# A change to a kernel

A Trainium2 kernel in Tile for eight cores. Each change is traced through the code before it is run; then its result is given, and at the end why.

## The inputs

From the reference program:

~~~python
D_MODEL = 1024
BATCH = 1
SEQ = 512
DEPTH = 1
N_HEADS = 8
HEAD_DIM = 64
ATTN_WIDTH = N_HEADS * HEAD_DIM
IDX_HEADS = 4
IDX_DIM = 64
TOPK_MAX = 256
Q_BLOCK = 128
POOL_WINDOWS = (2, 4, 8, 16)
POOL_GROUPS = 4
POOL_GROUP_DIM = 128
POOL_WIDTH = POOL_GROUPS * POOL_GROUP_DIM
D_FF = 2816
CONV_WIDTH = 3
EPS = 1e-6
N_MOD = 6
IN_SIZES = (ATTN_WIDTH, ATTN_WIDTH, ATTN_WIDTH,
            IDX_HEADS * IDX_DIM, IDX_DIM, IDX_HEADS,
            POOL_WIDTH,
            D_MODEL, D_MODEL)
IN_TOTAL = sum(IN_SIZES)
kernel_name = "hybrid_dsa_pool_convffn_block"
_drawn_inputs = setup_float32
def setup_float32(seed: int = 0) -> dict:
    key = jax.random.key(0)
    ks = jax.random.split(key, 20)
    f = jnp.float32
    D = D_MODEL
    nrm = lambda k, shape, fan: jax.random.normal(k, shape, f) * (fan ** -0.5)
    return {
        "x": jax.random.normal(ks[0], (BATCH, SEQ, D), f),
        "c": jax.random.normal(ks[1], (BATCH, D), f),
        "w_ada": nrm(ks[2], (DEPTH, D, N_MOD * D), D) * 0.5,
        "b_ada": jax.random.normal(ks[3], (DEPTH, N_MOD * D), f) * 0.02,
        "norm1_g": 1.0 + 0.05 * jax.random.normal(ks[4], (DEPTH, D), f),
        "w_in": nrm(ks[5], (DEPTH, D, IN_TOTAL), D),
        "q_norm_g": 1.0 + 0.05 * jax.random.normal(ks[6], (DEPTH, HEAD_DIM), f),
        "k_norm_g": 1.0 + 0.05 * jax.random.normal(ks[7], (DEPTH, HEAD_DIM), f),
        "w_attn_br": nrm(ks[8], (DEPTH, ATTN_WIDTH, D), ATTN_WIDTH),
        "w_pool_grp": nrm(ks[9], (DEPTH, POOL_GROUPS, POOL_GROUP_DIM, POOL_GROUP_DIM), POOL_GROUP_DIM),
        "pool_scale": 1.0 + 0.1 * jax.random.normal(ks[10], (DEPTH, POOL_WIDTH), f),
        "w_pool_br": nrm(ks[11], (DEPTH, POOL_WIDTH, D), POOL_WIDTH),
        "w_out": nrm(ks[12], (DEPTH, D, D), D),
        "norm2_g": 1.0 + 0.05 * jax.random.normal(ks[13], (DEPTH, D), f),
        "w_up": nrm(ks[14], (DEPTH, D, 2 * D_FF), D),
        "conv_w": nrm(ks[15], (DEPTH, CONV_WIDTH, 2 * D_FF), CONV_WIDTH),
        "conv_b": jax.random.normal(ks[16], (DEPTH, 2 * D_FF), f) * 0.02,
        "w_down": nrm(ks[17], (DEPTH, D_FF, D), D_FF),
    }
def setup_float32(seed=0):
    import zlib
    import numpy as np
    out = dict(_drawn_inputs(seed))
    spreads = {}
    factors = {'norm1_g': 3.005,
     'q_norm_g': 8.0,
     'k_norm_g': 8.0,
     'pool_scale': 3.569,
     'norm2_g': 3.736,
     'conv_b': 8.0}
    for name, (base, spread) in spreads.items():
        noise = np.random.default_rng([zlib.crc32(name.encode()), seed]).standard_normal(out[name].shape)
        drawn = base * np.exp(spread * noise) if base else spread * noise
        out[name] = __import__('jax').numpy.asarray(drawn.astype(out[name].dtype))
    for name, factor in factors.items():
        out[name] = (out[name] * factor).astype(out[name].dtype)
    return out
def setup_inputs():
    return {k: jnp.asarray(v).astype(jnp.bfloat16) for k, v in setup_float32(0).items()}
~~~

## The kernel

This version passes the check below. Parts that the changes do not touch are left out, as marked.

~~~python
import ml_dtypes
import numpy as np
import concourse.bass as bass
import concourse.tile as tile
from concourse import mybir
BF = mybir.dt.bfloat16
F32 = mybir.dt.float32
A = mybir.AluOpType
AF = mybir.ActivationFunctionType
X = mybir.AxisListType.X
ALL = ("core_a", "core_b", "hbm")
NEG = -1e30
# ... lines 13 to 15 left out
def input_shard_spec():
    return {
        "x": (None, ALL, None),
        "c": (None, ALL),
        "w_ada": (None, ALL, None),
        "w_attn_br": (None, None, ALL),
        "w_pool_br": (None, None, ALL),
    }
def _constants():
    eye = np.eye(128, dtype=np.float32)
    p = np.arange(128)
    ident = np.concatenate([eye, eye[:, :64] + eye[:, 64:]], 1)
    negi = np.where(eye[:, :64] + eye[:, 64:] > 0, NEG, 0.0)
    base = np.concatenate([ident, negi], 1)
    band = np.zeros((8, 128, 272), np.float32)
    for r in range(8):
        w = 2 << (r // 2)
        s, t = p[:, None], p[None, :]
        inside = (t >= s) & (t - s < w)
        band[r, :, 0:128] = inside / np.minimum(t + 1, w) - eye
        band[r, :, 128:256] = inside / w - eye
        e = np.arange(16)[None, :]
        band[r, :, 256:272] = (e + 128 - s < w) / w
    key = np.arange(512)
    causal = np.zeros((8, 64, 1024), np.float32)
    for r in range(8):
        late = key[None, :] > (64 * r + np.arange(64))[:, None]
        causal[r, :, 0:512] = np.where(late, MASKED, 0.0)
        causal[r, :, 512:1024] = late
    aug = np.zeros((8, 2, 1024), np.float32)
    for r in range(8):
        aug[r, :, 0:512] = 2.0 ** -(r + 1)
        aug[r, 0, 512:1024] = key // 8 * 8
        aug[r, 1, 512:1024] = key % 8
    bf = ml_dtypes.bfloat16
    return base.astype(bf), band.astype(bf), causal.astype(bf), aug.astype(bf), np.tile(ident[:, 128:192], (1, 2)).astype(np.float32)
def kernel(tc: tile.TileContext, ins: dict, outs: list) -> None:
    nc = tc.nc
    V, S, T, P = nc.vector, nc.scalar, nc.tensor, nc.gpsimd
    out = outs[0]
# ... lines 56 to 62 stand in the diff
        def bank(i, name, shape=(128, 512), dt=F32):
# ... lines 64 to 147 stand in the diff
        kiT = sbt([128, 8, 2, 64], BF, "kiT")
        pooled = sbt([64, 8, 512], BF, "pooled")
        mk = sbt([64, 8, 512], BF, "mk")
        oall = sbt([128, 8, 256], BF, "oall")
# ... lines 152 to 170 stand in the diff
            V.tensor_copy(scp[:, 0:1], sc32[:])
# ... lines 172 to 189 stand in the diff
            mhalf = sbt([128, 8], F32, "mhalf")
            V.memset(mhalf[:], -0.5)
            ms = sbt([64, 1], F32, "ms")
            V.tensor_scalar(out=ms[:], in0=ss[:], scalar1=1.0 / 1024, scalar2=EPS, op0=A.mult, op1=A.add)
            rstd = sbt([64, 1], F32, "rstd")
            P.tensor_tensor(out=rstd[:], in0=ms[:], in1=mhalf[0:64, 0:1], op=A.pow)
            dg = sbt([64, 2, 64], BF, "dg")
            V.tensor_scalar(out=dg[:, 0, :], in0=ident[0:64, 0:64], scalar1=rstd[:], scalar2=None, op0=A.mult)
# ... lines 198 to 203 stand in the diff
                    T.matmul(
                        psx[:, 64 * k : 64 * k + 64],
                        lhsT=xo[:, 128 * k : 128 * k + 128],
                        rhs=dg[:, h, :],
# ... lines 208 to 263 stand in the diff
                V.tensor_tensor(out=qb[rs, 1, :, rs], in0=psi[rs, 0:2, :], in1=qb[rs, 0, :, rs], op=A.subtract)
            wp = sbt([128, 2], F32, "wp")
# ... lines 266 to 283 stand in the diff
                src = pss if i == 0 else work
                V.max(m8[:, i, :], src[:])
                V.match_replace(work[:], m8[:, i, :], src[:], TAKEN)
            mask = sbt([64, 512], BF, "mask")
            V.scalar_tensor_tensor(
                out=mask[:], in0=work[:], scalar=TAKEN, in1=causal[:, 512:1024], op0=A.is_gt, op1=A.max
            )
            psq = [bank((0, 1)[j], f"psq{j}") for j in range(2)]
            for i in range(4):
                dst = psq[i // 2][:, 256 * (i % 2) : 256 * (i % 2) + 256]
                for k in range(8):
                    T.matmul(
                        dst, lhsT=hT[:, k, 2 * i : 2 * i + 2, :].rearrange("p r t -> p (r t)"), rhs=wq[:, k, :],
                        start=k == 0, stop=k == 7,
                    )
            ssq = sbt([128, 4, 2], F32, "ssq")
            vu = sbt([128, 4, 128], BF, "vu")
            qk = sbt([128, 4, 128], BF, "qk")
            for i in range(4):
                for j in range(2):
                    o = 256 * (i % 2) + 64 * j
# ... lines 305 to 314 stand in the diff
                op0=A.mult, op1=A.add,
# ... lines 316 to 328 stand in the diff
                    psp[:, 128 * i : 128 * i + 128], lhsT=vu[:, i, 64:128],
                    rhs=band[:, 0:128] if i == 0 else band[:, 128:256], start=True, stop=i == 0,
                )
                if i:
                    T.matmul(
                        psp[:, 128 * i : 128 * i + 16], lhsT=vu[:, i - 1, 64:128], rhs=band[:, 256:272],
                        start=False, stop=True,
# ... lines 336 to 342 stand in the diff
            pst = bank(2, "pst", (64, 2, 512), BF)
            for j in range(2):
                for i in range(4):
# ... lines 346 to 351 stand in the diff
                for k in range(8):
                    T.matmul(
                        psg[:], lhsT=wg[:, k, 128 * j : 128 * j + 128], rhs=hT[:, k, :, :],
                        start=k == 0, stop=k == 7,
                    )
                S.activation(tg[:, j, :], psg[:], AF.Tanh, scale=0.5)
            psgt = bank(3, "psgt", (128, 4, 128), BF)
            for g in range(4):
                T.transpose(psgt[:, g, :], wgrp[:, g, :], ident)
            wgT = sbt([128, 4, 128], BF, "wgT")
# ... lines 362 to 371 stand in the diff
                for r in range(4):
                    g, h = (4 * b + r) // 2, r % 2
                    T.matmul(
# ... lines 375 to 401 stand in the diff
                for h in range(2):
                    for k in range(4):
                        T.matmul(
                            psgr[64 * h : 64 * h + 64, 128 * k : 128 * k + 128],
                            lhsT=gb[:, j, 4 * h + k : 4 * h + k + 1].to_broadcast([128, 64]),
# ... lines 407 to 422 stand in the diff
            rinv = sbt([128, 4], F32, "rinv")
# ... lines 424 to 458 stand in the diff
                        psy[:], lhsT=wbr[64 * h : 64 * h + 64, r, :], rhs=oall[64 * h : 64 * h + 64, r, :],
                        start=r == 0, stop=r == 7,
                    )
                cs = slice(256 * h, 256 * h + 256)
                V.scalar_tensor_tensor(
# ... lines 464 to 470 stand in the diff
                    T.matmul(
# ... lines 472 to 496 stand in the diff
                    T.matmul(
                        psh[:, k, :], lhsT=x1b[64 * h : 64 * h + 64, 128 * k : 128 * k + 128],
                        rhs=dg2[64 * h : 64 * h + 64, :], start=True, stop=True,
                    )
                for k in range(4):
                    kk = 4 * h + k
                    if k % 2:
                        V.tensor_scalar(
                            out=h2[:, kk, :], in0=psh[:, k, :], scalar1=a2[:, kk : kk + 1],
                            scalar2=b2[:, kk : kk + 1], op0=A.mult, op1=A.add,
                        )
                    else:
                        S.activation(
# ... lines 510 to 516 stand in the diff
                psu[jh] = bank(b, f"psu{jh[0]}{jh[1]}")
            def up(jh, half):
                j, h = jh
                n = 128 if j < 2 else 96
                c0 = 352 * h + 128 * j
                for k in range(4):
                    kk = 4 * half + k
                    T.matmul(
# ... lines 525 to 561 stand in the diff
                        T.matmul(
                            psd[64 * h : 64 * h + 64, :], lhsT=actA[j][0:n, r, :],
# ... lines 564 to 574 stand in the diff
~~~

## The check

Each version is built for the chip and then run in the instruction-level simulator with its race detector on. The run must end, and the outputs must be finite and agree with the reference within bounds. A version can fail by a data race, a semaphore race, a deadlock, NaN or inf, wrong values, a read of memory that it has not written, or a refusal by the build. The simulator fills memory that was never written with NaN and refuses most reads of bytes that still belong to an earlier tile. Tile gives a tile its slot at its first write; tiles of one tag take their slots in the order in which the code first writes them, while other ready work may be reordered; a deadlock over slots is found when the kernel is built.

## Change 1, to the kernel above

~~~diff
--- before.py
+++ after.py
@@ -56,7 +56,6 @@
     base_d, band_d, causal_d, aug_d, i2f_d = [
         nc.inline_tensor(a, name=n) for a, n in zip(_constants(), ("cbase", "cband", "ccausal", "caug", "ci2f"))
     ]
-    pid = nc.sync.partition_id()
     with tc.sbuf_pool(name="sb", bufs=1) as sb, tc.psum_pool(name="ps", bufs=1) as pp:
         def sbt(shape, dt, name, tag=None):
             return sb.tile(shape, dt, name=name, tag=tag or name)
@@ -64,84 +63,79 @@
             return pp.tile(list(shape), dt, name=name, tag=f"bank{i}")
         def load(dst, src):
             nc.sync.dma_start(out=dst, in_=src)
-        xo = sbt([64, 1024], BF, "xo")
-        load(xo[:], ins["x"][0])
         ct = sbt([128, 1], BF, "ct")
-        load(ct[:], ins["c"].rearrange("o p -> p o"))
+        S.dma_start(out=ct[:], in_=ins["c"].rearrange("o p -> p o"))
         wa = sbt([128, 6144], BF, "wa")
         wad = ins["w_ada"][0]
         load(wa[:, 0:2048], wad[:, 0:2048])
+        xo = sbt([64, 1024], BF, "xo")
+        S.dma_start(out=xo[:], in_=ins["x"][0])
         cb = sbt([128, 256], BF, "cb")
         load(cb[:], base_d[:, :])
         ident, i2, negi = cb[:, 0:128], cb[:, 128:192], cb[:, 192:256]
-        vec = sbt([128, 128], BF, "vec")
-        V.memset(vec[:], 0.0)
+        veca = sbt([56, 128], BF, "veca")
         def rows(name):
             return ins[name].rearrange("o (k p) -> (o k) p", p=128)
-        load(vec[0:8, :], rows("norm1_g"))
-        load(vec[16:64, :], rows("b_ada"))
+        S.dma_start(out=veca[0:8, :], in_=rows("norm1_g"))
+        S.dma_start(out=veca[8:56, :], in_=rows("b_ada"))
         w_in = ins["w_in"][0].rearrange("(k p) n -> p k n", p=128)
-        widx = sbt([128, 8, 388], BF, "widx")
-        load(widx[:, :, 0:320], w_in[:, :, 1536:1856])
-        load(widx[:, :, 320:388], w_in[:, :, 1792:1860])
-        load(vec[8:16, :], rows("norm2_g"))
-        load(vec[64:68, :], rows("pool_scale"))
-        cwd = ins["conv_w"][0].rearrange("j (h n) -> j h n", h=2)
-        cbd = ins["conv_b"].rearrange("o (h n) -> o h n", h=2)
-        for h in range(2):
-            load(vec[68 + 2 * h : 70 + 2 * h, :], cbd[0, h, bass.ds(pid * 352, 256)].rearrange("(t p) -> t p", p=128))
-            load(vec[72 + h : 73 + h, 0:96], cbd[0:1, h, bass.ds(pid * 352 + 256, 96)])
-            for j in range(3):
-                q = 74 + 6 * j
-                load(
-                    vec[q + 2 * h : q + 2 * h + 2, :],
-                    cwd[j, h, bass.ds(pid * 352, 256)].rearrange("(t p) -> t p", p=128),
-                )
-                load(vec[q + 4 + h : q + 5 + h, 0:96], cwd[j : j + 1, h, bass.ds(pid * 352 + 256, 96)])
+        widx = sbt([128, 8, 324], BF, "widx")
+        load(widx[:], w_in[:, :, 1536:1860])
+        pid = nc.sync.partition_id()
+        causal = sbt([64, 1024], BF, "causal")
+        load(causal[:], causal_d[bass.ds(pid, 1), :, :].rearrange("o p f -> (o p) f"))
         i2f = sbt([128, 128], F32, "i2f")
         load(i2f[:], i2f_d[:, :])
-        causal = sbt([64, 1024], BF, "causal")
-        load(causal[:], causal_d[bass.ds(pid, 1), :, :].rearrange("o p f -> (o p) f"))
+        wq = sbt([128, 8, 256], BF, "wq")
+        for i, off in enumerate((0, 512, 1024, 1860)):
+            load(wq[:, :, 64 * i : 64 * i + 64], w_in[:, :, bass.ds(pid * 64 + off, 64)])
         gqk = sbt([64, 2], BF, "gqk")
         load(gqk[:, 0:1], ins["q_norm_g"].rearrange("o p -> p o"))
         load(gqk[:, 1:2], ins["k_norm_g"].rearrange("o p -> p o"))
-        wq = sbt([128, 8, 256], BF, "wq")
-        for i, off in enumerate((0, 512, 1024, 1860)):
-            load(wq[:, :, 64 * i : 64 * i + 64], w_in[:, :, bass.ds(pid * 64 + off, 64)])
-        wg = sbt([128, 8, 256], BF, "wg")
-        for i, off in enumerate((2372, 3396)):
-            load(wg[:, :, 128 * i : 128 * i + 128], w_in[:, :, bass.ds(pid * 128 + off, 128)])
-        band = sbt([128, 272], BF, "band")
-        load(band[:], band_d[bass.ds(pid, 1), :, :].rearrange("o p f -> (o p) f"))
         qT = sbt([66, 512], BF, "qT")
         kT = sbt([66, 512], BF, "kT")
         aug = aug_d[bass.ds(pid, 1), :, :].rearrange("o p f -> (o p) f")
         load(qT[64:66, :], aug[:, 0:512])
         load(kT[64:66, :], aug[:, 512:1024])
+        band = sbt([128, 272], BF, "band")
+        load(band[:], band_d[bass.ds(pid, 1), :, :].rearrange("o p f -> (o p) f"))
+        wg = sbt([128, 8, 256], BF, "wg")
+        vecb = sbt([12, 128], BF, "vecb")
+        cvv = sbt([8, 352], BF, "cvv")
         wgrp = sbt([128, 4, 128], BF, "wgrp")
-        load(wgrp[:], ins["w_pool_grp"][0].rearrange("g c d -> c g d"))
         wpb = sbt([128, 4, 128], BF, "wpb")
-        load(wpb[:], ins["w_pool_br"][0].rearrange("(g d) n -> d g n", d=128))
-        load(wa[:, 2048:6144], wad[:, 2048:6144])
         wbr = sbt([128, 8, 128], BF, "wbr")
-        for h in range(2):
-            load(wbr[64 * h : 64 * h + 64, :, :], ins["w_attn_br"][0].rearrange("(r d) n -> d r n", d=64))
+        xh = sbt([128, 512], BF, "xh")
+        wup = sbt([128, 8, 704], BF, "wup")
         wout = sbt([128, 8, 1024], BF, "wout")
-        load(wout[:], ins["w_out"][0].rearrange("(k p) n -> p k n", p=128))
-        xh = sbt([128, 512], BF, "xh")
-        for h in range(2):
-            load(xh[64 * h : 64 * h + 64, :], ins["x"][0, :, 512 * h : 512 * h + 512])
-        wup = sbt([128, 8, 704], BF, "wup")
-        w_up = ins["w_up"][0].rearrange("(k p) n -> p k n", p=128)
-        for h in range(2):
-            load(wup[:, :, 352 * h : 352 * h + 352], w_up[:, :, bass.ds(pid * 352 + 2816 * h, 352)])
         w_down = ins["w_down"][0].rearrange("(r q) n -> q r n", r=8)
-        def load_down(j):
+        wd = [sbt([128, 8, 1024], BF, f"wd{j}") for j in range(2)]
+        def gate(dst):
+            P.memset(dst, 0.0)
+        def load_branches():
+            load(vecb[0:8, :], rows("norm2_g"))
+            load(vecb[8:12, :], rows("pool_scale"))
+            load(cvv[0:2, :], ins["conv_b"].rearrange("o (h n) -> (o h) n", h=2)[:, bass.ds(pid * 352, 352)])
+            cwd = ins["conv_w"][0].rearrange("j (h n) -> j h n", h=2)
+            for j in range(3):
+                load(cvv[2 + 2 * j : 4 + 2 * j, :], cwd[j, :, bass.ds(pid * 352, 352)])
+            for i, off in enumerate((2372, 3396)):
+                load(wg[:, :, 128 * i : 128 * i + 128], w_in[:, :, bass.ds(pid * 128 + off, 128)])
+            load(wgrp[:], ins["w_pool_grp"][0].rearrange("g c d -> c g d"))
+            load(wpb[:], ins["w_pool_br"][0].rearrange("(g d) n -> d g n", d=128))
+            load(wa[:, 2048:6144], wad[:, 2048:6144])
+            for h in range(2):
+                load(wbr[64 * h : 64 * h + 64, :, :], ins["w_attn_br"][0].rearrange("(r d) n -> d r n", d=64))
+            for h in range(2):
+                load(xh[64 * h : 64 * h + 64, :], ins["x"][0, :, 512 * h : 512 * h + 512])
+            w_up = ins["w_up"][0].rearrange("(k p) n -> p k n", p=128)
+            for h in range(2):
+                load(wup[:, :, 352 * h : 352 * h + 352], w_up[:, :, bass.ds(pid * 352 + 2816 * h, 352)])
+            load(wout[:], ins["w_out"][0].rearrange("(k p) n -> p k n", p=128))
+        def load_down(j, parts):
             n = 128 if j < 2 else 96
-            t = sbt([128, 8, 1024], BF, f"wd{j}", tag="wout" if j == 2 else None)
-            load(t[0:n, :, :], w_down[128 * j : 128 * j + n, :, :])
-            return t
-        wd = [load_down(0), load_down(1)]
+            for c in parts:
+                load(wd[j][0:n, 2 * c : 2 * c + 2, :], w_down[128 * j : 128 * j + n, 2 * c : 2 * c + 2, :])
         mg1 = sbt([128, 8, 16], F32, "mg1")
         mg2 = sbt([128, 8, 32], F32, "mg2")
         hT = sbt([128, 8, 8, 64], BF, "hT")
@@ -152,19 +146,32 @@
         mT = sbt([128, 8, 64], BF, "mT")
         h2T = [sbt([128, 8, 256], BF, f"h2T{i}") for i in range(2)]
         actA = [sbt([128, 8, 64], BF, f"actA{j}") for j in range(3)]
-        fall = sbt([128, 8, 512], BF, "fall")
-        shared = [mg1, mg2, hT, kiT, pooled, mk, oall, mT, *h2T, *actA, fall]
+        fall = [sbt([128, 8, 256], BF, f"fall{j}") for j in range(2)]
+        shared = [mg1, mg2, hT, kiT, pooled, mk, oall, mT, *h2T, *actA, *fall]
         G = [list(range(8))]
-        with tc.collective(replica_groups=G, shared_outs=[t[:] for t in shared], sems=14) as cc:
+        with tc.collective(replica_groups=G, shared_outs=[t[:] for t in shared], sems=17) as cc:
             sems = list(cc.sems)
-            def gather(dst, src, pattern="R p f -> S p R f"):
+            warm_count = [0]
+            zero = sbt([128, 512], BF, "zero")
+            P.memset(zero[:], 0.0)
+            def warm(b, n):
+                warm_count[0] += 1
+                t = bank(b, f"warm{warm_count[0]}")
+                for _ in range(n):
+                    T.matmul(t[:], lhsT=zero[:, 0:128], rhs=zero[:], start=True, stop=True)
+            def send(dst, src, pattern="R p f -> S p R f"):
                 s = sems.pop(0)
-                inc = cc.remote_dma_broadcast_einops(dst, src, remote_sem=s, repeat=pattern)
+                return dst, s, cc.remote_dma_broadcast_einops(dst, src, remote_sem=s, repeat=pattern)
+            def send_all(dst, src):
+                s = sems.pop(0)
+                return dst, s, cc.remote_dma_broadcast_einops(dst, src, remote_sem=s, rearrange="R p S f -> S p R f")
+            def recv(handle):
+                dst, s, inc = handle
                 cc.wait_inc(s, inc, acquire=[dst])
-            def alltoall(dst, src):
-                s = sems.pop(0)
-                inc = cc.remote_dma_broadcast_einops(dst, src, remote_sem=s, rearrange="R p S f -> S p R f")
-                cc.wait_inc(s, inc, acquire=[dst])
+            tiny = sbt([128, 1], F32, "tiny")
+            V.memset(tiny[:], 0.0)
+            S.activation(tiny[:], tiny[:], AF.Silu)
+            warm(7, 14)
             sc32 = sbt([128, 1], F32, "sc32")
             S.activation(sc32[:], ct[:], AF.Silu)
             scp = sbt([128, 2], BF, "scp")
@@ -172,18 +179,17 @@
             V.tensor_tensor(out=scp[:, 1:2], in0=sc32[:], in1=scp[:, 0:1], op=A.subtract)
             def mod_partials(ps, first, n):
                 for t in range(n):
-                    T.matmul(
-                        ps[:, 2 * t : 2 * t + 2],
-                        lhsT=wa[:, 128 * (first + t) : 128 * (first + t) + 128],
-                        rhs=scp[:],
-                        start=True,
-                        stop=True,
-                    )
-            psm = bank(0, "psm", (128, 32))
+                    for h in range(2):
+                        T.matmul(
+                            ps[:, t : t + 1], lhsT=wa[:, 128 * (first + t) : 128 * (first + t) + 128],
+                            rhs=scp[:, h : h + 1], start=h == 0, stop=h == 1,
+                        )
+            psm = bank(0, "psm", (128, 16))
             mod_partials(psm, 0, 16)
             mp1 = sbt([128, 16], F32, "mp1")
-            V.tensor_reduce(out=mp1[:], in_=psm[:].rearrange("p (t h) -> p t h", h=2), op=A.add, axis=X)
-            gather(mg1[:], mp1[:])
+            V.tensor_copy(mp1[:], psm[:])
+            x_mg1 = send(mg1[:], mp1[:])
+            recv(x_mg1)
             junk = sbt([128, 1024], BF, "junk")
             ss = sbt([64, 1], F32, "ss")
             S.activation(junk[0:64, :], xo[:], AF.Square, accum_out=ss[:])
@@ -198,6 +204,10 @@
             V.scalar_tensor_tensor(
                 out=dg[:, 1, :], in0=ident[0:64, 0:64], scalar=rstd[:], in1=dg[:, 0, :], op0=A.mult, op1=A.subtract
             )
+            psv = bank(2, "psv", (128, 56), BF)
+            T.transpose(psv[:], veca[:], ident[0:56, 0:56])
+            vt = sbt([128, 56], F32, "vt")
+            S.copy(vt[:], psv[:])
             psx = bank(1, "psx")
             for k in range(8):
                 for h in range(2):
@@ -208,56 +218,66 @@
                         start=h == 0,
                         stop=h == 1,
                     )
-            psv = bank(2, "psv", (128, 128), BF)
-            T.transpose(psv[:], vec[:], ident)
-            vt = sbt([128, 128], F32, "vt")
-            V.tensor_copy(vt[:], psv[:])
+            warm(7, 10)
             mod1 = sbt([128, 16], F32, "mod1")
             V.tensor_reduce(out=mod1[:], in_=mg1[:].rearrange("p r t -> p t r"), op=A.add, axis=X)
-            V.tensor_tensor(out=mod1[:], in0=mod1[:], in1=vt[:, 16:32], op=A.add)
+            V.tensor_tensor(out=mod1[:], in0=mod1[:], in1=vt[:, 8:24], op=A.add)
             a1 = sbt([128, 8], F32, "a1")
             V.scalar_tensor_tensor(
                 out=a1[:], in0=mod1[:, 8:16], scalar=1.0, in1=vt[:, 0:8], op0=A.add, op1=A.mult
             )
-            h32 = sbt([128, 512], F32, "h32")
-            for k in range(8):
-                sl = slice(64 * k, 64 * k + 64)
-                if k % 2 == 0:
-                    V.tensor_scalar(
-                        out=h32[:, sl], in0=psx[:, sl], scalar1=a1[:, k : k + 1], scalar2=mod1[:, k : k + 1],
-                        op0=A.mult, op1=A.add,
-                    )
-                else:
-                    S.activation(
-                        h32[:, sl], psx[:, sl], AF.Identity, scale=a1[:, k : k + 1], bias=mod1[:, k : k + 1]
-                    )
-            hhi = sbt([128, 512], BF, "hhi")
-            hlo = sbt([128, 512], BF, "hlo")
-            S.copy(hhi[:], h32[:])
-            V.tensor_tensor(out=hlo[:], in0=h32[:], in1=hhi[:], op=A.subtract)
-            gather(hT[:], hhi[:].rearrange("p (k t) -> p k t", k=8), "R p k t -> S p k R t")
-            psi = bank(2, "psi", (128, 3, 64))
+            h32 = [sbt([128, 256], F32, f"h32{i}") for i in range(2)]
+            hhi = [sbt([128, 256], BF, f"hhi{i}") for i in range(2)]
+            hlo = [sbt([128, 256], BF, f"hlo{i}") for i in range(2)]
+            for i in range(2):
+                for j in range(4):
+                    k = 4 * i + j
+                    dst, src = h32[i][:, 64 * j : 64 * j + 64], psx[:, 64 * k : 64 * k + 64]
+                    if j < 2 + i:
+                        V.tensor_scalar(
+                            out=dst, in0=src, scalar1=a1[:, k : k + 1], scalar2=mod1[:, k : k + 1],
+                            op0=A.mult, op1=A.add,
+                        )
+                    else:
+                        S.activation(dst, src, AF.Identity, scale=a1[:, k : k + 1], bias=mod1[:, k : k + 1])
+                S.copy(hhi[i][:], h32[i][:])
+            for i in range(2):
+                V.tensor_tensor(out=hlo[i][:], in0=h32[i][:], in1=hhi[i][:], op=A.subtract)
+            parts = [(src, k) for src in (hhi, hlo) for k in range(8)]
+            def rows_of(src, k):
+                return src[k // 4][:, 64 * (k % 4) : 64 * (k % 4) + 64]
+            psk = bank(2, "psk", (128, 64))
+            for n, (src, k) in enumerate(parts):
+                for g in range(2):
+                    T.matmul(
+                        psk[64 * g : 64 * g + 64, :], lhsT=widx[:, k, 256:320], rhs=rows_of(src, k),
+                        start=n == 0, stop=n == 15,
+                    )
+            kp = sbt([128, 2, 64], BF, "kp")
+            S.copy(kp[:, 0, :], psk[:])
+            V.tensor_tensor(out=kp[:, 1, :], in0=psk[:], in1=kp[:, 0, :], op=A.subtract)
+            x_ki = send(kiT[:].rearrange("p r h t -> p r (h t)"), kp[:].rearrange("p h t -> p (h t)"))
+            x_h = [
+                send(hT[:, 4 * i : 4 * i + 4, :, :], hhi[i][:].rearrange("p (k t) -> p k t", k=4), "R p k t -> S p k R t")
+                for i in range(2)
+            ]
+            psi = bank(0, "psi", (128, 2, 64))
             psw = bank(3, "psw", (128, 4))
-            for m in (2, 0, 1):
-                for k in range(8):
-                    for h, src in enumerate((hhi, hlo)):
-                        T.matmul(
-                            psi[:, m, :], lhsT=widx[:, k, 128 * m : 128 * m + 128], rhs=src[:, 64 * k : 64 * k + 64],
-                            start=(k == 0 and h == 0), stop=(k == 7 and h == 1),
-                        )
-            for g in range(2):
-                for k in range(8):
-                    for h, src in enumerate((hhi, hlo)):
-                        T.matmul(
-                            psw[64 * g : 64 * g + 64, :], lhsT=src[:, 64 * k : 64 * k + 64],
-                            rhs=widx[:, k, 384:388], start=(k == 0 and h == 0), stop=(k == 7 and h == 1),
-                        )
-            kp = sbt([128, 2, 64], BF, "kp")
-            S.copy(kp[:, 0, :], psi[:, 2, :])
-            V.tensor_tensor(out=kp[:, 1, :], in0=psi[:, 2, :], in1=kp[:, 0, :], op=A.subtract)
-            gather(kiT[:].rearrange("p r h t -> p r (h t)"), kp[:].rearrange("p h t -> p (h t)"))
+            for m in range(2):
+                for n, (src, k) in enumerate(parts):
+                    T.matmul(
+                        psi[:, m, :], lhsT=widx[:, k, 128 * m : 128 * m + 128], rhs=rows_of(src, k),
+                        start=n == 0, stop=n == 15,
+                    )
+            for n, (src, k) in enumerate(parts):
+                for g in range(2):
+                    T.matmul(
+                        psw[64 * g : 64 * g + 64, :], lhsT=rows_of(src, k), rhs=widx[:, k, 320:324],
+                        start=n == 0, stop=n == 15,
+                    )
+            warm(7, 4)
             qb = sbt([128, 2, 2, 128], BF, "qb")
-            V.memset(qb[:], 0.0)
+            P.memset(qb[:], 0.0)
             for g in range(2):
                 rs = slice(64 * g, 64 * g + 64)
                 S.copy(qb[rs, 0, :, rs], psi[rs, 0:2, :])
@@ -266,18 +286,24 @@
             for g in range(2):
                 rs = slice(64 * g, 64 * g + 64)
                 V.tensor_copy(wp[rs, :], psw[rs, :].rearrange("p (j g) -> p j g", g=2)[:, :, g])
+            recv(x_ki)
+            for x in x_h:
+                recv(x)
+            gate(vecb[0:1, 0:1])
+            load_branches()
             psl = [bank(4 + j, f"psl{j}") for j in range(2)]
-            for j in range(2):
+            for j in (1, 0):
                 for n, (qh, kh) in enumerate(((0, 0), (1, 0), (0, 1))):
                     T.matmul(psl[j][:], lhsT=qb[:, qh, j, :], rhs=kiT[:, :, kh, :], start=n == 0, stop=n == 2)
             s0 = sbt([128, 512], F32, "s0")
             r1 = sbt([128, 512], F32, "r1")
+            S.activation(r1[:], psl[1][:], AF.Relu)
             V.tensor_scalar(out=s0[:], in0=psl[0][:], scalar1=0.0, scalar2=wp[:, 0:1], op0=A.max, op1=A.mult)
-            S.activation(r1[:], psl[1][:], AF.Relu)
             V.scalar_tensor_tensor(out=s0[:], in0=r1[:], scalar=wp[:, 1:2], in1=s0[:], op0=A.mult, op1=A.add)
+            warm(7, 3)
             pss = bank(6, "pss", (64, 512))
-            T.matmul(pss[:], lhsT=i2f[:, 0:64], rhs=s0[:], start=True, stop=False)
-            T.matmul(pss[:], lhsT=ident[0:64, 0:64], rhs=causal[:, 0:512], start=False, stop=True)
+            T.matmul(pss[:], lhsT=ident[0:64, 0:64], rhs=causal[:, 0:512], start=True, stop=False)
+            T.matmul(pss[:], lhsT=i2f[:, 0:64], rhs=s0[:], start=False, stop=True)
             work = sbt([64, 512], F32, "work")
             m8 = sbt([64, 16, 8], F32, "m8")
             for i in range(16):
@@ -305,10 +331,11 @@
                     S.activation(
                         junk[:, 0:64], psq[i // 2][:, o : o + 64], AF.Square, accum_out=ssq[:, i, j : j + 1]
                     )
-            for j in range(2):
-                S.copy(
-                    vu[:, 2 * j : 2 * j + 2, :], psq[j][:].rearrange("p (i c) -> p i c", i=2)[:, :, 128:256]
-                )
+                if i % 2:
+                    S.copy(
+                        vu[:, i - 1 : i + 1, :],
+                        psq[i // 2][:].rearrange("p (i c) -> p i c", i=2)[:, :, 128:256],
+                    )
             rq = sbt([128, 8], F32, "rq")
             P.tensor_scalar(
                 out=rq[:], in0=ssq[:].rearrange("p i j -> p (i j)"), scalar1=1.0 / 64, scalar2=EPS,
@@ -316,13 +343,6 @@
             )
             rq2 = sbt([128, 8], F32, "rq2")
             P.tensor_tensor(out=rq2[:], in0=rq[:], in1=mhalf[:], op=A.pow)
-            for i in range(4):
-                for j in range(2):
-                    o = 256 * (i % 2) + 64 * j
-                    S.activation(
-                        qk[:, i, 64 * j : 64 * j + 64], psq[i // 2][:, o : o + 64], AF.Copy,
-                        scale=rq2[:, 2 * i + j : 2 * i + j + 1],
-                    )
             psp = bank(3, "psp", (64, 512))
             for i in range(4):
                 T.matmul(
@@ -336,7 +356,14 @@
                     )
             plo = sbt([64, 512], BF, "plo")
             S.copy(plo[:], psp[:])
-            gather(pooled[:], plo[:])
+            x_pool = send(pooled[:], plo[:])
+            for i in range(4):
+                for j in range(2):
+                    o = 256 * (i % 2) + 64 * j
+                    S.activation(
+                        qk[:, i, 64 * j : 64 * j + 64], psq[i // 2][:, o : o + 64], AF.Copy,
+                        scale=rq2[:, 2 * i + j : 2 * i + j + 1],
+                    )
             gq32 = sbt([64, 2], F32, "gq32")
             S.activation(gq32[:, 0:1], gqk[:, 0:1], AF.Copy, scale=0.125)
             S.copy(gq32[:, 1:2], gqk[:, 1:2])
@@ -346,6 +373,18 @@
                     T.transpose(pst[:, j, 128 * i : 128 * i + 128], qk[:, i, 64 * j : 64 * j + 64], ident)
             for j, dst in enumerate((qT, kT)):
                 S.activation(dst[0:64, :], pst[:, j, :], AF.Copy, scale=gq32[:, j : j + 1])
+            psv2 = bank(3, "psv2", (128, 12), BF)
+            T.transpose(psv2[:], vecb[:], ident[0:12, 0:12])
+            vt2 = sbt([128, 12], F32, "vt2")
+            S.copy(vt2[:], psv2[:])
+            psv3 = bank(3, "psv3", (128, 3, 8), BF)
+            for j in range(3):
+                n = 128 if j < 2 else 96
+                T.transpose(psv3[0:n, j, :], cvv[:, 128 * j : 128 * j + n], ident[0:8, 0:8])
+            vt3 = sbt([128, 3, 8], F32, "vt3")
+            for j in range(3):
+                n = 128 if j < 2 else 96
+                S.copy(vt3[0:n, j, :], psv3[0:n, j, :])
             tg = sbt([128, 2, 512], F32, "tg")
             for j in range(2):
                 psg = bank(7, f"psg{j}")
@@ -362,10 +401,12 @@
             S.copy(wgT[:], psgt[:])
             wps = sbt([128, 4, 128], BF, "wps")
             for g in range(4):
-                P.tensor_scalar(
-                    out=wps[:, g, :], in0=wpb[:, g, :], scalar1=vt[:, 64 + g : 65 + g], scalar2=0.0,
-                    op0=A.mult, op1=A.add,
-                )
+                S.activation(wps[:, g, :], wpb[:, g, :], AF.Copy, scale=vt2[:, 8 + g : 9 + g])
+            psm2 = bank(2, "psm2", (128, 32))
+            mod_partials(psm2, 16, 32)
+            mp2 = sbt([128, 32], F32, "mp2")
+            S.copy(mp2[:], psm2[:])
+            x_mg2 = send(mg2[:], mp2[:])
             weff = sbt([64, 8, 128], BF, "weff")
             for b in range(2):
                 pse = bank(3, f"pse{b}", (64, 4, 128))
@@ -375,27 +416,26 @@
                         pse[:, r, :], lhsT=wgT[:, g, 64 * h : 64 * h + 64], rhs=wps[:, g, :], start=True, stop=True
                     )
                 S.copy(weff[:, 4 * b : 4 * b + 4, :], pse[:])
+            recv(x_pool)
             psyp = bank(7, "psyp")
             for r in range(8):
                 T.matmul(psyp[:], lhsT=weff[:, r, :], rhs=pooled[:, r, :], start=r == 0, stop=r == 7)
             yp = sbt([128, 512], F32, "yp")
-            V.scalar_tensor_tensor(out=yp[:], in0=tg[:, 1, :], scalar=1.0, in1=psyp[:], op0=A.add, op1=A.mult)
-            psm2 = bank(3, "psm2", (128, 64))
-            mod_partials(psm2, 16, 32)
-            mp2 = sbt([128, 32], F32, "mp2")
-            V.tensor_reduce(out=mp2[:], in_=psm2[:].rearrange("p (t h) -> p t h", h=2), op=A.add, axis=X)
-            gather(mg2[:], mp2[:])
+            S.copy(yp[:], psyp[:])
+            P.tensor_scalar(out=tg[:, 1, :], in0=tg[:, 1, :], scalar1=1.0, scalar2=None, op0=A.add)
+            P.tensor_tensor(out=yp[:], in0=tg[:, 1, :], in1=yp[:], op=A.mult)
+            recv(x_mg2)
             mod2 = sbt([128, 32], F32, "mod2")
-            V.tensor_reduce(out=mod2[:], in_=mg2[:].rearrange("p r t -> p t r"), op=A.add, axis=X)
-            V.tensor_tensor(out=mod2[:], in0=mod2[:], in1=vt[:, 32:64], op=A.add)
+            for n in (4, 2, 1):
+                P.tensor_tensor(out=mg2[:, 0:n, :], in0=mg2[:, 0:n, :], in1=mg2[:, n : 2 * n, :], op=A.add)
+            P.tensor_tensor(out=mod2[:], in0=mg2[:, 0, :], in1=vt[:, 24:56], op=A.add)
             b2 = mod2[:, 8:16]
             a2 = sbt([128, 8], F32, "a2")
-            V.scalar_tensor_tensor(
-                out=a2[:], in0=mod2[:, 16:24], scalar=1.0, in1=vt[:, 8:16], op0=A.add, op1=A.mult
-            )
+            P.tensor_scalar(out=a2[:], in0=mod2[:, 16:24], scalar1=1.0, scalar2=None, op0=A.add)
+            P.tensor_tensor(out=a2[:], in0=a2[:], in1=vt2[:, 0:8], op=A.mult)
             gb = sbt([128, 2, 8], BF, "gb")
-            V.tensor_scalar(out=gb[:, 0, :], in0=mod2[:, 0:8], scalar1=0.5, scalar2=None, op0=A.mult)
-            V.tensor_copy(gb[:, 1, :], mod2[:, 24:32])
+            S.activation(gb[:, 0, :], mod2[:, 0:8], AF.Copy, scale=0.5)
+            S.copy(gb[:, 1, :], mod2[:, 24:32])
             grow = sbt([128, 2, 512], F32, "grow")
             for j in range(2):
                 psgr = bank(3, f"psgr{j}")
@@ -407,16 +447,33 @@
                             rhs=ident, start=True, stop=True,
                         )
                 S.copy(grow[:, j, :], psgr[:])
-            gather(mk[:], mask[:])
+            on_pe = [(0, 1), (1, 1), (2, 1), (2, 0)]
+            taps = sbt([128, 4, 3, 128], BF, "taps")
+            for q, (j, h) in enumerate(on_pe):
+                n = 128 if j < 2 else 96
+                for t in range(3):
+                    S.activation(
+                        taps[0:n, q, t, :], ident[0:n, :], AF.Copy,
+                        scale=vt3[0:n, j, 2 + 2 * t + h : 3 + 2 * t + h],
+                    )
+            x_mk = send(mk[:], mask[:])
             pssc = [bank(b, f"pssc{i}") for i, b in enumerate((4, 5, 0, 1))]
             for i in range(4):
                 w = 128 * (i + 1)
                 T.matmul(pssc[i][:, 0:w], lhsT=qT[:, 128 * i : 128 * i + 128], rhs=kT[:, 0:w], start=True, stop=False)
+            warm(3, 10)
+            S.activation(tiny[:], tiny[:], AF.Exp)
+            recv(x_mk)
+            gate(wd[0][0:1, 0, 0:1])
+            load_down(0, range(4))
+            for i in (3, 2, 1, 0):
+                w = 128 * (i + 1)
                 for h in range(2):
                     T.matmul(
                         pssc[i][64 * h : 64 * h + 64, 0:w], lhsT=negi[0:64, :], rhs=mk[:, 2 * i + h, 0:w],
                         start=False, stop=True,
                     )
+            warm(3, 3)
             pexp = sbt([128, 4, 512], BF, "pexp")
             nmax = sbt([128, 4], F32, "nmax")
             rsum = sbt([128, 4], F32, "rsum")
@@ -424,35 +481,45 @@
             dgr = sbt([128, 4, 128], BF, "dgr")
             pT = sbt([128, 4, 4, 128], BF, "pT")
             pso = bank(2, "pso", (128, 256))
-            for i in range(4):
+            ob = sbt([128, 256], BF, "ob")
+            for i in (3, 2, 1, 0):
                 w = 128 * (i + 1)
                 V.tensor_reduce(out=nmax[:, i : i + 1], in_=pssc[i][:, 0:w], op=A.max, axis=X, negate=True)
                 S.activation(
                     pexp[:, i, 0:w], pssc[i][:, 0:w], AF.Exp, bias=nmax[:, i : i + 1],
                     accum_out=rsum[:, i : i + 1],
                 )
+            x_o = []
+            for i in (3, 2, 1, 0):
                 V.reciprocal(rinv[:, i : i + 1], rsum[:, i : i + 1])
                 V.tensor_scalar(out=dgr[:, i, :], in0=ident, scalar1=rinv[:, i : i + 1], scalar2=None, op0=A.mult)
-                pspt = bank((6, 7)[i % 2], f"pspt{i}", (128, 4, 128))
+                pspt = bank((6, 3, 7, 6)[i], f"pspt{i}", (128, 4, 128))
                 for j in range(i + 1):
                     T.matmul(
                         pspt[:, j, :], lhsT=pexp[:, i, 128 * j : 128 * j + 128], rhs=dgr[:, i, :], start=True, stop=True
                     )
                 if i % 2:
+                    V.tensor_copy(pT[:, i, 0 : i + 1, :], pspt[:, 0 : i + 1, :])
+                else:
                     S.copy(pT[:, i, 0 : i + 1, :], pspt[:, 0 : i + 1, :])
-                else:
-                    V.tensor_copy(pT[:, i, 0 : i + 1, :], pspt[:, 0 : i + 1, :])
+                rs = slice(64 * (i // 2), 64 * (i // 2) + 64)
                 for j in range(i + 1):
                     T.matmul(
-                        pso[64 * (i // 2) : 64 * (i // 2) + 64, 128 * (i % 2) : 128 * (i % 2) + 128],
+                        pso[rs, 128 * (i % 2) : 128 * (i % 2) + 128],
                         lhsT=vu[:, j, 0:64], rhs=pT[:, i, j, :], start=j == 0, stop=j == i,
                     )
-            ob = sbt([128, 256], BF, "ob")
-            V.tensor_copy(ob[:], pso[:])
-            gather(oall[:], ob[:])
+                if i % 2 == 0:
+                    if i:
+                        S.copy(ob[rs, :], pso[rs, :])
+                    else:
+                        V.tensor_copy(ob[rs, :], pso[rs, :])
+                    x_o.append(send(oall[rs], ob[rs, :]))
+            S.activation(tiny[:], tiny[:], AF.Silu)
             mg = sbt([128, 512], BF, "mg")
             mt = sbt([128, 512], F32, "mt")
-            for h in range(2):
+            warm(6, 8)
+            for h, x in zip((1, 0), x_o):
+                recv(x)
                 psy = bank((4, 5)[h], f"psy{h}", (128, 256))
                 for r in range(8):
                     T.matmul(
@@ -464,7 +531,11 @@
                     out=mt[:, cs], in0=tg[:, 0, cs], scalar=1.0, in1=psy[:], op0=A.add, op1=A.mult
                 )
                 V.tensor_tensor(out=mg[:, cs], in0=mt[:, cs], in1=yp[:, cs], op=A.add)
-            alltoall(mT[:], mg[:].rearrange("p (s t) -> p s t", s=8))
+            x_m = send_all(mT[:], mg[:].rearrange("p (s t) -> p s t", s=8))
+            warm(6, 8)
+            recv(x_m)
+            gate(wd[1][0:1, 0, 0:1])
+            load_down(1, range(3))
             pso2 = bank(0, "pso2")
             for k in range(8):
                 for h in range(2):
@@ -472,25 +543,27 @@
                         pso2[64 * h : 64 * h + 64, :], lhsT=mT[:, k, :], rhs=wout[:, k, 512 * h : 512 * h + 512],
                         start=k == 0, stop=k == 7,
                     )
-            wd.append(load_down(2))
             x1 = sbt([128, 512], F32, "x1")
             x1b = sbt([128, 512], BF, "x1b")
-            V.tensor_tensor(out=x1[:], in0=grow[:, 0, :], in1=pso2[:], op=A.mult)
-            V.tensor_tensor(out=x1[:], in0=x1[:], in1=xh[:], op=A.add)
-            ss2 = sbt([128, 1], F32, "ss2")
-            V.tensor_copy(x1b[:], x1[:])
-            S.activation(junk[:, 0:512], x1[:], AF.Square, accum_out=ss2[:])
+            xg = sbt([128, 512], F32, "xg")
+            ss2 = sbt([128, 2], F32, "ss2")
+            for c in range(2):
+                cs = slice(256 * c, 256 * c + 256)
+                V.tensor_tensor(out=xg[:, cs], in0=grow[:, 0, cs], in1=pso2[:, cs], op=A.mult)
+                V.tensor_tensor(out=x1b[:, cs], in0=xg[:, cs], in1=xh[:, cs], op=A.add)
+                S.activation(junk[:, cs], x1b[:, cs], AF.Square, accum_out=ss2[:, c : c + 1])
             pss2 = bank(1, "pss2", (128, 1))
-            T.matmul(
-                pss2[:], lhsT=i2f[:], rhs=ss2[:], start=True, stop=True
-            )
+            for c in range(2):
+                T.matmul(pss2[:], lhsT=i2f[:], rhs=ss2[:, c : c + 1], start=c == 0, stop=c == 1)
             ms2 = sbt([128, 1], F32, "ms2")
             V.tensor_scalar(out=ms2[:], in0=pss2[:], scalar1=1.0 / 1024, scalar2=EPS, op0=A.mult, op1=A.add)
             rstd2 = sbt([128, 1], F32, "rstd2")
             P.tensor_tensor(out=rstd2[:], in0=ms2[:], in1=mhalf[:, 0:1], op=A.pow)
+            warm(6, 8)
             dg2 = sbt([128, 64], BF, "dg2")
             V.tensor_scalar(out=dg2[:], in0=i2, scalar1=rstd2[:], scalar2=None, op0=A.mult)
             h2 = sbt([128, 8, 64], BF, "h2")
+            x_h2 = []
             for h in range(2):
                 psh = bank((2, 3)[h], f"psh{h}", (128, 4, 64))
                 for k in range(4):
@@ -510,7 +583,15 @@
                             h2[:, kk, :], psh[:, k, :], AF.Identity, scale=a2[:, kk : kk + 1],
                             bias=b2[:, kk : kk + 1],
                         )
-                gather(h2T[h][:], h2[:, 4 * h : 4 * h + 4, :].rearrange("p k t -> p (k t)"))
+                x_h2.append(send(h2T[h][:], h2[:, 4 * h : 4 * h + 4, :].rearrange("p k t -> p (k t)")))
+            for x in x_h2:
+                recv(x)
+            wd.append(sbt([128, 8, 1024], BF, "wd2", tag="wout"))
+            gate(wd[1][0:1, 6, 0:1])
+            load_down(1, range(3, 4))
+            load_down(2, range(4))
+            P.tensor_tensor(out=x1[:], in0=xg[:], in1=xh[:], op=A.add)
+            warm(2, 7)
             psu = {}
             order = [(j, h) for j in range(3) for h in range(2)]
             for b, jh in zip((0, 4, 5, 6, 7, 1), order):
@@ -525,37 +606,45 @@
                         psu[jh][0:n, :], lhsT=wup[:, kk, c0 : c0 + n], rhs=h2T[half][:, :, 64 * k : 64 * k + 64],
                         start=kk == 0, stop=kk == 7,
                     )
-            for jh in order:
-                up(jh, 0)
             act = sbt([128, 3, 512], BF, "act", tag="wg")
-            cva = sbt([128, 6, 512], F32, "cva", tag="wa")
+            cva = sbt([128, 2, 512], F32, "cva", tag="wa")
             saa = sbt([128, 3, 512], F32, "saa", tag="widx")
-            for j in range(3):
-                n = 128 if j < 2 else 96
-                cv = []
-                for h in range(2):
-                    up((j, h), 1)
-                    u = psu[(j, h)]
-                    def wcol(row):
-                        return vt[0:n, row : row + 1]
-                    q = (2 * h + j) if j < 2 else 4 + h
-                    t = cva[:, 2 * j + h, :]
-                    S.activation(t[0:n, :], u[0:n, :], AF.Identity, scale=wcol(74 + 12 + q), bias=wcol(68 + q))
+            ub = sbt([128, 4, 512], BF, "ub")
+            x_a = {}
+            def bias(j, h):
+                n = 128 if j < 2 else 96
+                return vt3[0:n, j, h : h + 1]
+            def conv_dve(j, h):
+                u, t = psu[(j, h)], cva[:, j, :]
+                S.activation(t[:], u[:], AF.Identity, scale=vt3[:, j, 6 + h : 7 + h], bias=bias(j, h))
+                for back, row in ((1, 4), (2, 2)):
                     V.scalar_tensor_tensor(
-                        out=t[0:n, 1:512], in0=u[0:n, 0:511], scalar=wcol(74 + 6 + q), in1=t[0:n, 1:512],
-                        op0=A.mult, op1=A.add,
-                    )
-                    V.scalar_tensor_tensor(
-                        out=t[0:n, 2:512], in0=u[0:n, 0:510], scalar=wcol(74 + q), in1=t[0:n, 2:512],
-                        op0=A.mult, op1=A.add,
-                    )
-                    cv.append(t)
-                sa = saa[:, j, :]
-                S.activation(sa[0:n, :], cv[0][0:n, :], AF.Silu)
-                V.tensor_tensor(out=act[0:n, j, :], in0=sa[0:n, :], in1=cv[1][0:n, :], op=A.mult)
-                alltoall(actA[j][0:n], act[0:n, j, :].rearrange("p (s t) -> p s t", s=8))
+                        out=t[:, back:512], in0=u[:, 0 : 512 - back], scalar=vt3[:, j, row + h : row + h + 1],
+                        in1=t[:, back:512], op0=A.mult, op1=A.add,
+                    )
+                S.activation(saa[:, j, :], t[:], AF.Silu)
+            def conv_copy(j, h):
+                n = 128 if j < 2 else 96
+                S.copy(ub[0:n, on_pe.index((j, h)), :], psu[(j, h)][0:n, :])
+            def conv_pe(j, h):
+                n = 128 if j < 2 else 96
+                q = on_pe.index((j, h))
+                psc = bank({(0, 1): 4, (1, 1): 6, (2, 1): 1, (2, 0): 7}[(j, h)], f"psc{j}{h}")
+                for back, t in ((0, 2), (1, 1), (2, 0)):
+                    T.matmul(
+                        psc[0:n, back:512], lhsT=taps[0:n, q, t, 0:n], rhs=ub[0:n, q, 0 : 512 - back],
+                        start=back == 0, stop=back == 2,
+                    )
+                return psc
+            def finish_act(j, psc):
+                n = 128 if j < 2 else 96
+                V.scalar_tensor_tensor(
+                    out=act[0:n, j, :], in0=psc[0:n, :], scalar=bias(j, 1), in1=saa[0:n, j, :],
+                    op0=A.add, op1=A.mult,
+                )
+                return send_all(actA[j][0:n], act[0:n, j, :].rearrange("p (s t) -> p s t", s=8))
             psd = bank(2, "psd")
-            for j in range(3):
+            def down(j):
                 n = 128 if j < 2 else 96
                 for r in range(8):
                     for h in range(2):
@@ -564,11 +653,41 @@
                             rhs=wd[j][0:n, r, 512 * h : 512 * h + 512],
                             start=(j == 0 and r == 0), stop=(j == 2 and r == 7),
                         )
+            for jh in order:
+                up(jh, 0)
+            up((0, 0), 1)
+            conv_dve(0, 0)
+            up((0, 1), 1)
+            conv_copy(0, 1)
+            up((1, 0), 1)
+            psc0 = conv_pe(0, 1)
+            x_a[0] = finish_act(0, psc0)
+            conv_dve(1, 0)
+            up((1, 1), 1)
+            conv_copy(1, 1)
+            up((2, 0), 1)
+            conv_copy(2, 0)
+            psc1 = conv_pe(1, 1)
+            x_a[1] = finish_act(1, psc1)
+            up((2, 1), 1)
+            conv_copy(2, 1)
+            psc2a = conv_pe(2, 0)
+            S.activation(saa[0:96, 2, :], psc2a[0:96, :], AF.Silu, bias=bias(2, 0))
+            psc2 = conv_pe(2, 1)
+            x_a[2] = finish_act(2, psc2)
+            for j in range(3):
+                recv(x_a[j])
+                down(j)
             fin = sbt([128, 512], F32, "fin")
-            finb = sbt([128, 512], BF, "finb")
-            V.tensor_tensor(out=fin[:], in0=grow[:, 1, :], in1=psd[:], op=A.mult)
-            V.tensor_tensor(out=finb[:], in0=fin[:], in1=x1[:], op=A.add)
-            gather(fall[:], finb[:])
-            od = out[0].rearrange("(r t) (h f) -> h t r f", t=64, h=2)
-            for h in range(2):
-                nc.sync.dma_start(out=od[h], in_=fall[64 * h : 64 * h + 64, :, :])
+            finb = sbt([128, 2, 256], BF, "finb")
+            x_f = []
+            for c in range(2):
+                cs = slice(256 * c, 256 * c + 256)
+                V.tensor_tensor(out=fin[:, cs], in0=grow[:, 1, cs], in1=psd[:, cs], op=A.mult)
+                V.tensor_tensor(out=finb[:, c, :], in0=fin[:, cs], in1=x1[:, cs], op=A.add)
+                x_f.append(send(fall[c][:], finb[:, c, :]))
+            od = out[0].rearrange("(r t) (h c f) -> h c t r f", t=64, h=2, c=2)
+            for c in range(2):
+                recv(x_f[c])
+                for h in range(2):
+                    nc.sync.dma_start(out=od[h, c], in_=fall[c][64 * h : 64 * h + 64, :, :])
~~~

### Trace

1. The diff, hunk by hunk.
 - Loads: `vec` becomes `veca` [56,128], `vecb` [12,128] and `cvv` [8,352]; `widx` shrinks to 324 columns. Later loads move into `load_branches` and `load_down`, behind `gate` memsets.
 - Collective: `fall` is split in two, `sems` goes 14 to 17, and `gather` becomes `send`/`recv`. `zero` and `warm` are new.
 - Modulation: `psm` has 16 columns and accumulates hi/lo in PSUM.
 - Front: `h32`/`hhi`/`hlo` are split; `psk` is in bank 2, `psi` in bank 0, `psw` in bank 3.
 - Middle: `pss` matmuls are swapped; `psv2` and `psv3` are new tiles in bank 3, and `psm2` moves to bank 2; Pool now does `mod2`, `a2` and `yp`; `taps` is new.
 - Attention: the block order is reversed, the `pspt` banks change, `ob` goes out in halves.
 - Tail: `xg` is new, `ss2` has two columns, `wd` arrives in pieces, the convolution is split between DVE and PE with `ub` and `psc`, and the output goes in two halves.

2. Semaphores. Sends: mg1 1, ki 1, h 2, pool 1, mg2 1, mk 1, o 2, m 1, h2 2, act 3, f 2. The sum is 17, equal to `sems=17`. Each handle is received once. Closed by `sems.pop(0)`: no semaphore is reused.

3. Does each received region match its consumer? Block i=2 finishes rows 64:128 and sends first, then i=0 sends rows 0:64. `zip((1, 0), x_o)` reads `oall[64 * h ...]` with h=1 first, so they match. `hT` halves take k 0..3 and 4..7, and both are received before `psq`. `x_pool`, `x_mg2`, `x_mk`, `x_m`, `x_h2`, `x_a[j]` and `x_f[c]` are received just before their readers.

4. Could a wait close a cycle? On every core each `send` depends only on receives written earlier: `x_mk` follows mask, `x_o` follows `recv(x_mk)`, `x_m` follows both `x_o`, and `x_a` follows both `x_h2`. The program is the same on all cores, so no receive stands before the send that meets it.

5. Row indices. `veca` rows 0:8 are norm1 and 8:56 are b_ada, so `vt[:, 8:24]` and `vt[:, 24:56]` give 16 and 32 columns. `vecb` gives norm2 in `vt2[:, 0:8]` and pool_scale in `vt2[:, 8 + g]`. `cvv` rows are 0:2 bias and 2+2j+h tap j. `conv_dve` uses 6+h (tap 2), 4+h (tap 1, back 1) and 2+h (tap 0, back 2). `taps[..., t, :]` is scaled by `2 + 2 * t + h` and paired as (0,2), (1,1), (2,0). Consistent.

6. Unwritten bytes? `psv3` is written 0:96 for j=2, copied 0:96, and every j=2 reader uses n=96. `taps`, `ub`, `saa` and `act` follow the same n. `load_down(1)` covers c=0..2, then c=3 after the second gate; `load_down(2)` follows `wd.append`, so the name exists. `mod2` is wholly written by the last Pool add. `x1` is written by Pool before `finb`. Nothing unwritten is read.

7. Do the gates order correctly? `gate(vecb[0:1, 0:1])` is a memset under bytes that `load(vecb[0:8, :])` overwrites; Tile orders write after write. Rows 8:12 need no memset. The gate only delays the load, and no needed byte is zeroed after it.

8. PSUM groups. `psk` interleaves two g groups, each with `start=n == 0`, on partitions 0:64 and 64:128. The Trainium skill's PSUM page clears bits per bank and written quadrant, so the groups stay apart; `psw` likewise. `psi` runs m=0 to its end before m=1 starts, and `mod_partials` finishes each column before the next, so a clear meets only finished data. `psc` first writes columns 0:512 with start, then adds on 1:512 and 2:512. `pss2` has one start and one add.

9. Bank order, by first write.
 - Bank 0: psm, psi, psq0, pssc2, pso2, psu00.
 - Bank 1: psx, psq1, pssc3, pss2, psu21, psc21.
 - Bank 2: psv, psk, pst, psm2, pso, psh0, warm, psd.
 - Bank 3: psw, psp, psv2, psv3, psgt, pse0/1, psgr0/1, warm, pspt1, psh1.
 - Bank 4: psl0, pssc0, psy0, psu01, psc01.
 - Bank 5: psl1, pssc1, psy1, psu10.
 - Bank 6: pss, pspt3, pspt0, warm, psu11, psc11.
 - Bank 7: warm, psg0/1, psyp, pspt2, psu20, psc20.
 Does any tile wait on itself? `psc01` needs `psu01` released, whose last reader is `conv_copy(0, 1)`; that precedes `conv_pe(0, 1)`. The same holds for (1,1), (2,0) and (2,1). Tile orders two engines on one bank, so `ob[rs]` copies do not collide with PE on `pso`.

10. Operands. Pool's new operations touch only SBUF (among them `mg2`, `a2`, `tg`, `yp`, `xg`, `xh`). The in-place fold reads `mg2[:, 0:n]` and `mg2[:, n : 2 * n]`, disjoint halves in the same partitions, so the cross-core Pool hazard does not arise. DVE operations with `psc`, `psd` or `pso2` have one PSUM input each. Warm matmuls write 512 fp32, exactly one bank.

11. Values. conv_w is bf16, so `taps` are exact; `ub` and `x1b` add one bf16 rounding. The indexer keeps hi plus lo. `od[h, c]` maps column 512h+256c+f, matching `finb[:, c, :]`.

12. Space, bytes per partition.
 - Inputs and constants: wa 12288, xo 2048, cb 512, veca 256, widx slot 6144 (saa), causal 2048, i2f 512, wq 4096, qT+kT 2048, band 544, wg 4096, vecb+cvv 960, wgrp+wpb 2048, wbr 2048, xh 1024, wup 11264, wout 16384, wd 32768: 101088.
 - Shared: mg 1536, hT 8192, kiT 2048, pooled+mk 16384, oall 4096, mT 1024, h2T 8192, actA 3072, fall 8192: 52736, making 153824.
 - Working tiles: zero through plo 19200, vt group and dg 624, tg to grow 14336, taps 3072, attention 9728, mg+mt 3072, x1+x1b+xg 5120, dg2+h2 1152, ub 4096, fin+finb 3072: 63472.
 - Total 217296 plus about 1 KiB of small tiles, near 213 KiB.
 The SBUF page gives 224 KiB active and about 208 KiB after the descriptor scratch. The total exceeds the second and is under the first. The added tiles are mainly ub 4096, taps 3072, xg 2048 and zero 1024. No printed line issues a DMA from the Pool queue by a `dma_start`, which is what that scratch serves, but no printed line shows the builder's reserve either. This stays an open risk of refusal.

13. Weighing. Semaphores, banks, indices, slots and operands close. The riskiest new accesses are the `psc` tiles in banks just vacated by `psu`; `S.copy(ub[0:n, on_pe.index((j, h)), :], psu[(j, h)][0:n, :])` closes them. The only fault left open is space, which is possible if the 16 KiB reserve holds. The forecast leans to a pass, with refusal for space as the chief alternative.

Verdict before the run: it passes the check (chance of passing: 62 in 100).

### Result

The version was refused by the build.

~~~text
ValueError: Not enough space for pool "sb" with 213.3125 kb per partition, max_allocated=0 in MemoryType.SB. There was 207.8740234375 kb per partition left
Pool allocated at kernel.py:67
~~~

## Trying a fix

Step 12 left this open: its near-213 KiB is the message's 213.3125 for `sb`, against 207.8740234375 left. At least 5.4385 KiB must go. `ub` fits the slot of dead `wq` (4 KiB), and `xg` that of dead `s0` (2 KiB), with no engine work changed.

~~~diff
--- before.py
+++ after.py
@@ -546,5 +546,5 @@
             x1 = sbt([128, 512], F32, "x1")
             x1b = sbt([128, 512], BF, "x1b")
-            xg = sbt([128, 512], F32, "xg")
+            xg = sbt([128, 512], F32, "xg", tag="s0")
             ss2 = sbt([128, 2], F32, "ss2")
             for c in range(2):
@@ -610,5 +610,5 @@
             cva = sbt([128, 2, 512], F32, "cva", tag="wa")
             saa = sbt([128, 3, 512], F32, "saa", tag="widx")
-            ub = sbt([128, 4, 512], BF, "ub")
+            ub = sbt([128, 4, 512], BF, "ub", tag="wq")
             x_a = {}
             def bias(j, h):
~~~

The pool falls by 6 KiB to 207.3125, about 0.56 KiB under the limit. `wq` is last read by the `psq` matmuls and `s0` by the `pss` matmul, both long before `ub` and `xg` are first written, so neither slot can close a cycle. The margin is thin, and the refusal came before any simulation, so a race or a wrong value may still show. A pass is the likelier outcome. Chance of passing: 80 in 100.

The patched version passed the check.

The run confirms that 6 KiB less lets the pool fit and that the simulator finds no race and no wrong value; the patched version was not run on a chip. The patch cures the fault for the check. It gives up no overlap that the printed lines show: data already orders `ub` after the `psq` matmuls and `xg` after the `pss` matmul. Only about 0.56 KiB remains; `fin` in the slot of `r1` would free 2 KiB more.

## Why change 1 failed

The rule comes from the message: all slots of the pool must fit in what is left. The pool has `bufs=1`, and `sbt` uses `tag=tag or name`, so a tile without a shared tag adds its full size for the whole kernel. Before the change the pool fitted because `ub`, `taps`, `xg` and `zero`, 10240 bytes together, did not exist.

On a chip. The build refuses this version, so no program exists and nothing reaches a chip.

The trace in hindsight. Step 12 went wrong at its limit, not its sum. It named "about 208 KiB after the descriptor scratch" and saw that the total exceeded it.

It then reasoned that the scratch serves Pool DMAs, that "No printed line issues a DMA from the Pool queue", and left refusal as "an open risk". The lean to a pass needed the reserve to depend on the queues a kernel uses, which nothing printed supports. The SBUF page's size table subtracts 16 KiB with no such condition. Step 13 then called the fault of space only "possible if the 16 KiB reserve holds", although with that reserve the trace's own sum made refusal certain.

Step 7's "The gate only delays the load" is loose: `recv` executes nothing and acquires only its own buffer, so it does not hold the `P.memset` of `gate`. Any delay must come from the Pool queue or from tile dependencies.

To carry over. When a change adds tiles under their own tags to a `bufs=1` pool, add up one slot per tag and compare the sum with about 208 KiB per partition, the usable figure of the SBUF page, not with 224 KiB.
